# A change to a kernel

A Trainium2 kernel in raw Bass. Each change is traced through the code before it is run; then its result is given, and at the end why.

## The inputs

From the reference program:

~~~python
D_MODEL = 1024
BATCH = 1
SEQ = 512
DEPTH = 2
DEC_BATCH = 1
DEC_SEQ = 32
PAST_LEN = 128
CHUNK = 64
HEAD_DIM = 64
A_HEADS = 4
A_PREV_CHUNKS = 8
A_BAND = A_PREV_CHUNKS * CHUNK
A_REL_CLIP = 128
B_HEADS = 8
B_NOPE = 64
B_ROPE = 32
B_V = 64
B_Q_RANK = 384
B_KV_RANK = 256
ROPE_THETA = 10000.0
MLA_SCALE = (B_NOPE + B_ROPE) ** -0.5
Q_BLOCK = 128
C_HEADS = 4
C_KV_HEADS = 2
C_GROUP = C_HEADS // C_KV_HEADS
C_WINDOW = 128
C_BAND = (C_WINDOW // CHUNK) * CHUNK
T5_BUCKETS = 32
T5_MAX_DIST = 128
A_WIDTH = A_HEADS * HEAD_DIM
B_WIDTH = B_HEADS * B_V
C_WIDTH = C_HEADS * HEAD_DIM
MIX_WIDTH = A_WIDTH + B_WIDTH + C_WIDTH
IN_SIZES = (A_WIDTH, A_WIDTH, A_WIDTH, B_Q_RANK, B_KV_RANK, B_ROPE, C_WIDTH, C_KV_HEADS * HEAD_DIM, C_KV_HEADS * HEAD_DIM)
IN_WIDTH = sum(IN_SIZES)
IN_OFFSETS = tuple(int(o) for o in np.cumsum(IN_SIZES)[:-1])
FFN_HIDDEN = 2816
FFN_RESIDUAL = 0.5
EPS = 1e-6
NEG = -1e30
F32 = jnp.float32
kernel_name = 'hybrid_streaming_encoder_step'
~~~

The reference program's inputs, by name, type and shape:

~~~text
x_prompt: float32 [1, 512, 1024]
x_sample: float32 [1, 32, 1024]
cache_a_k: float32 [2, 1, 128, 4, 64]
cache_a_v: float32 [2, 1, 128, 4, 64]
cache_b_ckv: float32 [2, 1, 128, 256]
cache_b_krope: float32 [2, 1, 128, 32]
cache_c_k: float32 [2, 1, 128, 2, 64]
cache_c_v: float32 [2, 1, 128, 2, 64]
ffn1_norm: float32 [2, 1024]
ffn1_w_gu: float32 [2, 1024, 5632]
ffn1_w_down: float32 [2, 2816, 1024]
mix_norm: float32 [2, 1024]
w_in: float32 [2, 1024, 1952]
a_rel_bias: float32 [2, 257, 4]
b_q_norm: float32 [2, 384]
b_kv_norm: float32 [2, 256]
b_w_uq: float32 [2, 384, 8, 96]
b_w_uk: float32 [2, 256, 8, 64]
b_w_uv: float32 [2, 256, 8, 64]
c_sinks: float32 [2, 4]
t5_bias: float32 [32, 4]
w_out: float32 [2, 1024, 1024]
ffn2_norm: float32 [2, 1024]
ffn2_w_gu: float32 [2, 1024, 5632]
ffn2_w_down: float32 [2, 2816, 1024]
final_norm: float32 [1024]
~~~

## The kernel

This version passes the check below. Parts that the changes do not touch are left out, as marked.

~~~python
import math
from contextlib import ExitStack
import numpy as np
import concourse.bass as bass
from concourse import mybir
DEPTH, D, F = 2, 1024, 2816
SEQ, SAMPLE, PAST = 512, 32, 128
T = SEQ + SAMPLE
TK = T + PAST
HALF = T // 2
KHALF = TK // 2
P = 128
KD = D // P
NH = F // P
CHUNK = 64
CONSTS = 3 * P + CHUNK
HD = 64
AH, BH, CH, CKV = 4, 8, 4, 2
NOPE, ROPE = 64, 32
RQ, RKV = 384, 256
KQ, KKV = RQ // P, RKV // P
# ... lines 22 to 24 left out
MLA_SCALE = (NOPE + ROPE) ** -0.5
QK_SCALE = HD ** -0.5
UP_CHUNKS = 2 * NH
DOWN_SPLIT = (8, 7, 7)
# ... lines 29 to 44 left out
RAW, SPLIT, PAIRS, LEAD = 2, 4, 4, 3
STREAM = DEPTH * CHUNKS + LEAD
assert (STREAM - 1) % RAW == 0 and CHUNKS % SPLIT == 0 and JOBS % PAIRS == 0 and UP_CHUNKS % 4 == 0
W_CQ, W_CKV, W_KR, W_AV, W_CV, W_AK, W_AQ, W_CQC, W_CK = 0, 3, 5, 6, 8, 9, 11, 13, 15
G_MIX, G_FFN2, G_NEXT, G_Q, G_KV, GAINS = 0, KD, 2 * KD, 3 * KD, 3 * KD + KQ, 3 * KD + KQ + KKV
A_W, C_W = 4 * P, 2 * P + 1
S_W = SAMPLE + PAST
BIAS_A, BIAS_C = 0, AH * A_W
BIAS_SA = BIAS_C + CH * C_W
BIAS_SC = BIAS_SA + S_W
BIAS_W = BIAS_SC + S_W + 1
UQ_TILES = BH
M_UQ, M_UV, M_UK = 0, KQ * UQ_TILES * P, KQ * UQ_TILES * P + KKV * BH * HD
MLA_W = M_UK + KKV * 4 * P
QT = SEQ // P
ITEMS_AC = [(t, g, h) for t in range(QT) for g in "AC" for h in range(4)] + [(QT, g, 0) for g in "AC"]
ITEMS_B = [(t, "B", h) for t in range(QT) for h in range(BH)] + [(QT, "B", h) for h in (0, 4)]
ITEMS = ITEMS_AC + ITEMS_B
NI = len(ITEMS)
# ... lines 64 to 71 stand in the diff
    return t + (QT + 1) * (g == "B")
def group_end(n):
# ... lines 74 to 94 stand in the diff
for _i, _prep in enumerate(WIN_PREPS):
    WIN_SLOTS += [("job", WIN_FIRST + _i), _prep]
PREPS = len(WIN_SLOTS) - WIN_CHUNKS
assert len(WIN_SLOTS) % PAIRS == 0 and PREPS == QT + 4
def preps_until(slot):
    return sum(1 for kind, _ in WIN_SLOTS[:slot + 1] if kind != "job")
EXTRA_B = ([("uq", h, half) for h in range(BH) for half in range(2)] + [("uv", i, 0) for i in range(QT + 2)]
           + [("uk", k, half) for k in range(BH // 2) for half in range(2)])
EXTRA_OUT = [("out", m, half) for m in range(KD) for half in range(2)]
EXTRA = EXTRA_B + EXTRA_OUT
# ... lines 105 to 111 stand in the diff
def ends_chunk(e):
    return e >= FIRST_OUT and (e - FIRST_OUT) % PER_CHUNK == PER_CHUNK - 1
def extras_signalled(e):
    return sum(1 for i in range(e + 1) if not ends_chunk(i))
def extra_spare(e):
    return EXTRA_AT[e] >= NI and EXTRA_AT[e] % 2 == 0
def extra_before(e):
    return max((i for i in range(e) if extra_spare(i) == extra_spare(e)), default=None)
def extra_by_vector(e):
    return EXTRA[e][0] in ("uq", "out")
def extras_read(e, vector):
    return sum(1 for i in range(e + 1) if extra_by_vector(i) == vector)
def key_range(n):
    t, g, _ = ITEMS[n]
    first = max(0, t - 1) if g == "C" else 0
    return first * P, (t + 1 - first) * P
def score_width(n):
    t, g, _ = ITEMS[n]
    return (S_W if t == QT else key_range(n)[1]) + (g == "C")
def key_tiles(n):
    return 2 if ITEMS[n][0] == QT else key_range(n)[1] // P
def encoder_program(nc, x_in, w_stream, w_mla, gains_in, first_gain, tables_in, bias_in, consts_in,
# ... lines 134 to 137 left out
    with ExitStack() as ctx:
        def sb(name, shape, dt=f32, stack=ctx):
            return stack.enter_context(nc.sbuf_tensor(name, shape, dt))
        def sem(name):
            return ctx.enter_context(nc.semaphore(name))
# ... lines 143 to 152 left out
        ident, ones, sel, mask = (consts[:, i * P:min((i + 1) * P, CONSTS)] for i in range(4))
# ... lines 154 to 156 left out
        nmx = sb("nmx", [P, NI])
        rs = sb("rs", [P, NI])
        rinv = sb("rinv", [P, NI])
        with ExitStack() as a:
            xg_hi = sb("xg_hi", [P, KD, T], f32r, a)
            xg_lo = sb("xg_lo", [P, KD, T], f32r, a)
# ... lines 163 to 168 left out
        with ExitStack() as a:
            with ExitStack() as e:
                zq = sb("zq", [P, KQ, T], f32, e)
                mla_quv = sb("mla_quv", [P, M_UK], f32, e)
            with ExitStack() as e:
                kb = sb("kb", [P, BH, TK], f32, e)
            sb("place_of_kb", [P, max(KQ * T + M_UK, BH * TK)], f32, a)
            mla_k = sb("mla_k", [P, MLA_W - M_UK], f32, a)
            ckv = sb("ckv", [P, KKV, TK], f32, a)
            tab = sb("tab", [P, T], f32, a)
# ... lines 179 to 185 stand in the diff
                vb = sb("vb", [P, QT + 2, BH * HD], f32, e)
            sb("place_of_vb", [P, (QT + 2) * BH * HD], f32, a)
            aq = sb("aq", [P, 2, T], f32, a)
            ak = sb("ak", [P, 2, TK], f32, a)
            cq = sb("cq", [P, 2, T], f32, a)
            ck = sb("ck", [P, TK], f32, a)
# ... lines 192 to 198 stand in the diff
        banks = ctx.enter_context(nc.psum_tensor("banks", [P, 8, 512], f32))
        def pair(j, width=HALF):
            q = j % PAIRS
            return banks[:, 2 * q:2 * q + 2, 0:width]
        def halves(ap):
            return ap.rearrange("p (a b) -> p a b", a=2)
        S_BANKS, X_BANK, T_BANKS, O_BANKS = (0, 1, 2), 3, (4, 5), (6, 7)
# ... lines 206 to 227 left out
        keys_set = sem("keys_set")
        values_stored = sem("values_stored")
        output_done = sem("output_done")
        input_free = sem("input_free")
        biased = sem("biased")
        prep_done = sem("prep_done")
        prep_act = sem("prep_act")
        extra_done = sem("extra_done")
        extra_act, extra_dve = sem("extra_act"), sem("extra_dve")
        stores, rolled = sem("stores"), sem("rolled")
# ... lines 238 to 248 stand in the diff
        LATE_Y = (5, 6, 7)
        NORMS = 3
        EARLY = 5
        TABLES = 7 * 16
        PL = {output_done: KD // 2, lo_split: CHUNKS, hi_split: CHUNKS, chunk_used: CHUNKS, result_read: JOBS, xg_hi_set: 3 * KD,
              xg_set: 3 * KD, sq_one: 3 * (KD - 1), sq_sum: 3 * KD, norm_summed: NORMS, rms_set: NORMS, rstd_set: NORMS,
              gate_silu: 2 * NH, gate_ready: 2 * NH, h_hi_set: 2 * NH, h_set: 2 * NH, gains_loaded: 16,
              tables_loaded: TABLES, mla_loaded: 32, zsq_one: KQ + KKV - 2, zsq_sum: KQ + KKV, zq_gained: KQ,
              rope_part: 1, latent_rstd: 2, latent_set: KKV, tab_set: 1, keys_set: BH, values_stored: 32,
# ... lines 258 to 266 stand in the diff
            return l * PL[s] + (k + INIT.get(s, 0))
        def alone(eng):
            eng.wait_ge(const_loaded, 16)
        N_UP1, N_WIN, N_UP2 = 0, 1, 2
        block = ctx.enter_context(nc.Block())
        @block.sync
        def _(sp):
# ... lines 274 to 287 left out
        def _(act):
# ... lines 289 to 296 left out
            def gained_hi(l, m, job, column):
                act.wait_ge(result_read, nth(result_read, l, job + m + 1))
                nc.scalar.activation(xg_hi[:, m, :], x[:, m, :], ACT.Copy, scale=column).then_inc(xg_hi_set, 1)
# ... lines 300 to 326 left out
            def prep_result(l, slot):
                kind, k = WIN_SLOTS[slot]
                act.wait_ge(prep_done, nth(prep_done, l, preps_until(slot)))
                rows = SAMPLE if k == QT else P
                if kind == "kv_sum":
                    nc.scalar.activation(halves(gate[:, :]), pair(slot), ACT.Sqrt, bias=epsb[:, 0:1], scale=1.0 / RKV).then_inc(prep_act, 1)
                elif kind == "q_sum":
                    nc.scalar.activation(halves(up[:, :]), pair(slot), ACT.Sqrt, bias=epsb[:, 0:1], scale=1.0 / RQ).then_inc(prep_act, 1)
                elif kind == "key_rope":
                    nc.scalar.activation(halves(kr[:, 0:T]), pair(slot), ACT.Copy).then_inc(prep_act, 1)
                else:
                    nc.scalar.activation(vac[0:rows, k, :], banks[0:rows, 2 * (slot % PAIRS), 0:3 * P], ACT.Copy).then_inc(prep_act, 1)
            def extra_result(l, e):
                kind, k, half = EXTRA[e]
                if EXTRA[e] == ("uv", 0, 0):
                    act.wait_ge(values_stored, nth(values_stored, l, 32))
                act.wait_ge(extra_done, nth(extra_done, l, e + 1))
                rows = SAMPLE if k == QT else P
                if kind == "uv":
                    nc.scalar.activation(vb[0:rows, k, :], banks[0:rows, extra_bank(e), :], ACT.Copy).then_inc(extra_act, 1)
                else:
                    for i in range(2):
                        done = nc.scalar.activation(kb[0:NOPE, 2 * k + i, half * KHALF:(half + 1) * KHALF],
                                                    banks[NOPE * i:NOPE * (i + 1), extra_bank(e), 0:KHALF], ACT.Copy)
                    done.then_inc(extra_act, 1)
# ... lines 352 to 371 stand in the diff
                        e = EXTRA_OF[n]
                        if not extra_by_vector(e):
# ... lines 374 to 385 stand in the diff
                act.dma_start(x[:, k, :], x_in[:, k, :]).then_inc(x_loaded[k], 16)
            act.dma_start(consts[:, :], consts_in).then_inc(const_loaded, 16)
            split_hi(0, 0)
            act.wait_ge(gain_loaded, 16)
            for m in range(KD):
                act.wait_ge(x_loaded[m], 16)
                nc.scalar.activation(xg_hi[:, m, :], x[:, m, :], ACT.Copy, scale=gain0[:, m:m + 1]).then_inc(xg_hi_set, 1)
# ... lines 393 to 399 left out
            with act.Fori(0, DEPTH) as l:
# ... lines 401 to 407 left out
                act.dma_start(ckv[:, :, T:TK], ckv_cache_t[l]).then_inc(tables_loaded, 16)
                act.dma_start(kr[:, T:TK], kr_cache_t[l]).then_inc(tables_loaded, 16)
                act.dma_start(ak[:, :, T:TK], ak_cache_t[l]).then_inc(tables_loaded, 16)
                act.dma_start(ck[:, T:TK], ck_cache_t[l]).then_inc(tables_loaded, 16)
                act.dma_start(vac[:, QT + 1, :], v_cache[l]).then_inc(tables_loaded, 16)
                act.dma_start(mla_quv[:, :], w_mla[l, :, 0:M_UK]).then_inc(mla_loaded, 16)
                act.dma_start(mla_k[:, :], w_mla[l, :, M_UK:MLA_W]).then_inc(mla_loaded, 16)
                for slot, (kind, c) in enumerate(WIN_SLOTS):
                    if kind != "job":
                        prep_result(l, slot)
                        if kind == "key_rope":
                            act.wait_ge(prep_act, nth(prep_act, l, preps_until(slot)))
                            act.dma_start(kr_out[l], kr[0:ROPE, 0:T]).then_inc(stores, 16)
# ... lines 421 to 434 left out
                act.wait_ge(latent_set, nth(latent_set, l, KKV))
# ... lines 436 to 458 left out
        def _(pool):
            def square_and_add(tile, acc, one, total, first):
                if first:
                    nc.gpsimd.tensor_tensor(acc, tile, tile, ALU.mult).then_inc(total[0], 1)
                    return
                pool.wait_ge(*total)
                nc.gpsimd.tensor_tensor(sq[:, :], tile, tile, ALU.mult).then_inc(one[0], 1)
# ... lines 466 to 473 left out
            with pool.Fori(0, DEPTH) as l:
# ... lines 475 to 479 left out
                                       (sq_sum, nth(sq_sum, l, k * KD + m)), m == 0)
                norm(N_UP1, J_DOWN1)
                pool.wait_ge(norm_summed, nth(norm_summed, l, N_WIN + 1))
                for m in range(KQ):
                    pool.wait_ge(result_read, nth(result_read, l, J_WIN + W_CQ + m + 1))
                    square_and_add(zq[:, m, :], up[:, :], (zsq_one, nth(zsq_one, l, m)), (zsq_sum, nth(zsq_sum, l, m)), m == 0)
                for m in range(KKV):
# ... lines 487 to 496 stand in the diff
            for i, m in enumerate(LATE_Y):
                pool.wait_ge(y_gained, i + 1)
                nc.gpsimd.tensor_tensor(x[:, m, :], x[:, m, :], rstd[:, :], ALU.mult).then_inc(y_set[m], 1)
        @block.vector
        def _(dve):
            def split_lo(l, c, i=0):
                w = chunk_width(c)
                dve.wait_ge(hi_split, nth(hi_split, l, i * 4 + (c + 1)))
                nc.vector.scalar_tensor_tensor(w_lo[c % SPLIT][:, 0:w], raw[c % RAW][:, 0:w], 1.0,
                                               w_hi[c % SPLIT][:, 0:w].bitcast(f32), ALU.mult, ALU.subtract).then_inc(lo_split, 1)
            def gained_lo(m, column):
                nc.vector.scalar_tensor_tensor(xg_lo[:, m, :], x[:, m, :], column, xg_hi[:, m, :].bitcast(f32),
                                               ALU.mult, ALU.subtract).then_inc(xg_set, 1)
            def reciprocal_root(l, k):
                dve.wait_ge(rms_set, nth(rms_set, l, k + 1))
                nc.vector.reciprocal(rstd[:, :], rstd[:, :]).then_inc(rstd_set, 1)
                alone(dve)
                dve.wait_ge(rstd_set, nth(rstd_set, l, k + 1))
            def hidden_step(l, which, s, i, hi_tile, lo_tile):
                t = which * NH + s // 2 + 1
                if s % 2 == 0:
                    nc.vector.tensor_tensor(halves(gate[:, :]), pair(s), halves(rstd[:, :]), ALU.mult).then_inc(result_read, 1)
                    dve.wait_ge(gate_silu, nth(gate_silu, l, i * 2 + t))
                    nc.vector.scalar_tensor_tensor(gate[:, :], gate[:, :], 1.0, rstd[:, :], ALU.mult, ALU.mult).then_inc(gate_ready, 1)
                else:
                    dve.wait_ge(gate_ready, nth(gate_ready, l, i * 2 + t))
                    nc.vector.tensor_tensor(halves(up[:, :]), pair(s), halves(gate[:, :]), ALU.mult).then_inc(result_read, 1)
# ... lines 524 to 526 left out
                    nc.vector.scalar_tensor_tensor(lo_tile, up_as(lo_tile), 1.0, hi_tile.bitcast(f32), ALU.mult, ALU.subtract).then_inc(h_set, 1)
            def up_as(tile):
                return up[:, :] if len(tile.shape) == 2 else up[:, :].unsqueeze(1)
            def ffn(l, which):
# ... lines 531 to 543 left out
                for c in range(DOWN_CHUNKS):
                    split_lo(l, c_down + c + LEAD)
                    if c % 3 == 2:
                        m = c // 3
                        dve.wait_ge(chunk_used, nth(chunk_used, l, c_down + c + 1))
                        nc.vector.scalar_tensor_tensor(halves(x[:, m, :]), pair(m), 0.5, halves(x[:, m, :]), ALU.mult, ALU.add).then_inc(result_read, 1)
# ... lines 550 to 557 left out
            def extra_result(l, e):
                kind, k, half = EXTRA[e]
                columns = slice(half * HALF, (half + 1) * HALF)
                if ends_chunk(e):
                    dve.wait_ge(chunk_used, nth(chunk_used, l, WOUT + (e - FIRST_OUT) // PER_CHUNK + 1))
                else:
                    dve.wait_ge(extra_done, nth(extra_done, l, extras_signalled(e)))
                if kind == "uq":
                    nc.vector.tensor_tensor(qb(k, columns), banks[:, extra_bank(e), 0:HALF], tab[:, columns], ALU.mult).then_inc(extra_dve, 1)
                else:
                    nc.vector.scalar_tensor_tensor(x[:, k, columns], banks[:, extra_bank(e), 0:HALF], 1.0, x[:, k, columns],
                                                   ALU.mult, ALU.add).then_inc(extra_dve, 1)
            def items(l):
                for n in range(NI + LAGS):
                    if n < NI:
                        t, g, h = ITEMS[n]
                        w = score_width(n)
                        scores = banks[:, S_BANKS[n % S_RING], 0:w]
                        dve.wait_ge(scored, nth(scored, l, n + 1))
                        if g == "A":
                            b = BIAS_SA if t == QT else BIAS_A + h * A_W + A_W - w
                            nc.vector.tensor_tensor(scores, scores, bias[:, b:b + w], ALU.add).then_inc(biased, 1)
# ... lines 580 to 599 stand in the diff
                        else:
                            k = key_tiles(m)
                            nc.vector.tensor_copy(pts[m % P_RING][:, 0:k, :], bank[:, 0:k * P].rearrange("p (a b) -> p a b", b=P)).then_inc(copied_dve, 1)
                    if n in EXTRA_OF and extra_by_vector(EXTRA_OF[n]):
                        e = EXTRA_OF[n]
                        extra_result(l, e)
                        if ends_chunk(e):
                            split_lo(l, WOUT + SPLIT + (e - FIRST_OUT) // PER_CHUNK)
# ... lines 608 to 634 stand in the diff
            dve.sem_inc(result_read, PAIRS)
            split_lo(0, 0)
            for m in range(KD):
                dve.wait_ge(xg_hi_set, m + 1)
                gained_lo(m, gain0[:, m:m + 1])
                if m == KD - 2:
                    split_lo(0, 1)
            for m in range(EARLY, KD):
                place = gate if m == EARLY else up
                if m > EARLY + 1:
                    dve.wait_ge(late_sq, 2 * (m - EARLY) - 1)
                nc.vector.tensor_tensor(place[:, :], x[:, m, :], x[:, m, :], ALU.mult).then_inc(late_sq, 1)
# ... lines 647 to 650 left out
            with dve.Fori(0, DEPTH) as l:
                ffn(l, 0)
                reciprocal_root(l, N_WIN)
                for slot, (kind, c) in enumerate(WIN_SLOTS):
                    if kind == "kv_sum":
                        dve.wait_ge(prep_act, nth(prep_act, l, preps_until(slot)))
                        nc.vector.reciprocal(gate[:, :], gate[:, :]).then_inc(latent_rstd, 1)
                        dve.wait_ge(latent_rstd, nth(latent_rstd, l, 1))
                        for m in range(KKV):
                            nc.vector.scalar_tensor_tensor(ckv[:, m, 0:T], ckv[:, m, 0:T], gains[:, G_KV + m:G_KV + m + 1], gate[:, :],
                                                           ALU.mult, ALU.mult).then_inc(latent_set, 1)
                    if kind == "key_rope":
                        dve.wait_ge(prep_act, nth(prep_act, l, preps_until(WIN_SLOTS.index(("q_sum", 0)))))
                        nc.vector.reciprocal(up[:, :], up[:, :]).then_inc(latent_rstd, 1)
                        dve.wait_ge(latent_rstd, nth(latent_rstd, l, 2))
                        dve.wait_ge(rope_part, nth(rope_part, l, 1))
                        nc.vector.scalar_tensor_tensor(tab[:, :], tab[:, :], MLA_SCALE, up[:, :], ALU.mult, ALU.mult).then_inc(tab_set, 1)
                        dve.wait_ge(tab_set, nth(tab_set, l, 1))
                    if kind != "job":
# ... lines 670 to 672 left out
                    if c in range(W_AQ, W_AQ + 2) or c in range(W_CQC, W_CQC + 2):
                        place = aq[:, c - W_AQ, :] if c < W_CQC else cq[:, c - W_CQC, :]
                        nc.vector.scalar_tensor_tensor(halves(place), pair(slot), QK_SCALE, halves(rstd[:, :]), ALU.mult, ALU.mult).then_inc(result_read, 1)
                        continue
                    place = (zq[:, c - W_CQ, :] if c < W_CKV else ckv[:, c - W_CKV, 0:T] if c < W_KR else kr[:, 0:T] if c < W_AV
                             else vt[:, c - W_AV, :] if c < W_AK else ak[:, c - W_AK, 0:T] if c < W_AQ else ck[:, 0:T])
                    nc.vector.tensor_tensor(halves(place), pair(slot), halves(rstd[:, :]), ALU.mult).then_inc(result_read, 1)
                    if c == W_KR:
                        dve.wait_ge(tables_loaded, nth(tables_loaded, l, TABLES))
                        dve.wait_ge(result_read, nth(result_read, l, J_WIN + c + 1))
                        nc.vector.scalar_tensor_tensor(kr[:, 0:T], kr[:, 0:T], 1.0, tab[:, :], ALU.mult, ALU.mult).then_inc(rope_part, 1)
                split_lo(l, WOUT + LEAD)
                items(l)
                for m in range(KD):
# ... lines 687 to 690 left out
                    nc.vector.scalar_tensor_tensor(halves(x[:, m, :]), pair(m), 1.0, halves(x[:, m, :]), ALU.mult, ALU.add).then_inc(result_read, 1)
# ... lines 692 to 699 left out
            nc.vector.reciprocal(rstd[:, :], rstd[:, :]).then_inc(rstd_set, 1)
            dve.wait_ge(rstd_set, DEPTH * NORMS + 1)
            for m in range(KD):
                if m not in LATE_Y:
                    nc.vector.scalar_tensor_tensor(x[:, m, :], x[:, m, :], gains[:, G_NEXT + m:G_NEXT + m + 1], rstd[:, :],
                                                   ALU.mult, ALU.mult).then_inc(y_set[m], 1)
        @block.tensor
        def _(pe):
            mm = nc.tensor.matmul
            def tile_products(job, slot, k, hi, lo, first, last):
                wk = slice(k * P, (k + 1) * P)
                steps = [(w_hi, hi), (w_hi, lo), (w_lo, hi)]
                for n, (w, v) in enumerate(steps):
                    for half in range(2):
                        done = mm(banks[:, 2 * (job % PAIRS) + half, 0:HALF], w[slot][:, wk], v[:, half * HALF:(half + 1) * HALF],
                                  start=first and n == 0, stop=last and n == 2)
                return done
            def job8(l, c, j, i=0, first_norm=None, slot=None):
# ... lines 718 to 721 left out
                for k in range(KD):
                    if first_norm is not None:
                        pe.wait_ge(xg_set, nth(xg_set, l, first_norm * KD + k + 1 - KD))
                    done = tile_products(slot, c % SPLIT, k, xg_hi[:, k, :], xg_lo[:, k, :], k == 0, k == KD - 1)
                done.then_inc(chunk_used, 1)
            def sum_of(acc, job):
                for half in range(2):
                    done = mm(banks[:, 2 * (job % PAIRS) + half, 0:HALF], ones, acc[:, half * HALF:(half + 1) * HALF], start=True, stop=True)
# ... lines 730 to 744 left out
            def ffn(l, which):
# ... lines 746 to 750 left out
                with pe.Fori(0, KD // 4) as i:
                    for s in range(4 * len(DOWN_SPLIT)):
                        m, part = divmod(s, len(DOWN_SPLIT))
# ... lines 754 to 760 left out
                        for k in range(k0, k1):
                            done = tile_products(m, s % SPLIT, k - k0, h_hi[:, k, :], h_lo[:, k, :], k == 0, k == NH - 1)
                        done.then_inc(chunk_used, 1)
            def free_pair(l, slot):
                kind, c = WIN_SLOTS[slot - PAIRS]
# ... lines 766 to 769 left out
            def prep_unit(l, slot):
                kind, k = WIN_SLOTS[slot]
                bank = 2 * (slot % PAIRS)
                if kind == "kv_sum":
                    pe.wait_ge(zsq_sum, nth(zsq_sum, l, KQ + KKV))
                    done = sum_of(sqacc, slot)
                elif kind == "q_sum":
                    done = sum_of(up, slot)
                elif kind == "key_rope":
                    pe.wait_ge(rope_part, nth(rope_part, l, 1))
                    for half in range(2):
                        done = mm(banks[:, bank + half, 0:HALF], sel[NOPE:P, :], kr[NOPE:P, half * HALF:(half + 1) * HALF], start=True, stop=True)
                else:
# ... lines 783 to 785 left out
                    for m in range(3):
                        done = nc.tensor.transpose(banks[0:rows, bank, m * P:(m + 1) * P], vt[:, m, k * P:k * P + rows], ident)
                done.then_inc(prep_done, 1)
            def extra_product(l, e):
                kind, k, half = EXTRA[e]
                bank = extra_bank(e)
# ... lines 792 to 797 left out
                if kind == "uq":
                    for c in range(KQ):
                        at = M_UQ + (c * UQ_TILES + k) * P
                        done = mm(banks[:, bank, 0:HALF], mla_quv[:, at:at + P], zq[:, c, half * HALF:(half + 1) * HALF],
                                  start=c == 0, stop=c == KQ - 1)
                elif kind == "uv":
                    rows = SAMPLE if k == QT else P
                    at = k * P if k <= QT else T
                    for c in range(KKV):
                        w = M_UV + c * BH * HD
                        done = mm(banks[0:rows, bank, :], ckv[:, c, at:at + rows], mla_quv[:, w:w + BH * HD], start=c == 0, stop=c == KKV - 1)
                elif kind == "uk":
                    for c in range(KKV):
                        at = (c * 4 + k) * P
                        done = mm(banks[:, bank, 0:KHALF], mla_k[:, at:at + P], ckv[:, c, half * KHALF:(half + 1) * KHALF],
                                  start=c == 0, stop=c == KKV - 1)
                else:
                    o = e - FIRST_OUT
                    c = WOUT + o // PER_CHUNK
                    if o == 0:
                        pe.wait_ge(o_set, nth(o_set, l, QT + 1))
                    if o % PER_CHUNK == 0:
                        pe.wait_ge(lo_split, nth(lo_split, l, c + 1))
                    columns = slice(half * HALF, (half + 1) * HALF)
                    for f in range(KD // 2):
                        wk = slice(((k % 2) * (KD // 2) + f) * P, ((k % 2) * (KD // 2) + f + 1) * P)
                        for step, (w, v) in enumerate(((w_hi, xg_hi), (w_hi, xg_lo), (w_lo, xg_hi))):
                            done = mm(banks[:, bank, 0:HALF], w[c % SPLIT][:, wk], v[:, f, columns],
                                      start=f == 0 and step == 0, stop=f == KD // 2 - 1 and step == 2)
                done.then_inc(chunk_used if ends_chunk(e) else extra_done, 1)
            def output_job(l, m):
# ... lines 829 to 833 left out
                for f in range(KD // 2):
                    k = KD // 2 + f
                    done = tile_products(m, c % SPLIT, (m % 2) * (KD // 2) + f, xg_hi[:, k, :], xg_lo[:, k, :], f == 0, f == KD // 2 - 1)
                    if m == KD - 1 and f < KD // 2 - 1:
                        done.then_inc(input_free, 1)
                done.then_inc(chunk_used if m % 2 == 1 else output_done, 1)
            def scores(l, n):
                t, g, h = ITEMS[n]
                bank = S_BANKS[n % S_RING]
                if t < QT:
                    first, w = key_range(n)
                    q, keys, out = slice(t * P, (t + 1) * P), slice(first, first + w), banks[:, bank, 0:w]
                    if g == "A":
                        r = slice(HD * (h % 2), HD * (h % 2) + HD)
                        done = mm(out, aq[r, h // 2, q], ak[r, h // 2, keys], start=True, stop=True)
                    elif g == "B":
                        mm(out, qb(h, q), kb[:, h, keys], start=True, stop=True)
                        done = mm(banks[:, bank, w - CHUNK:w], ident, mask, start=False, stop=True, skip_group_check=True)
                    else:
                        j, i = divmod(h, CH // CKV)
                        r = slice(HD * j, HD * j + HD)
                        b = BIAS_C + h * C_W + C_W - 1 - w
                        mm(banks[:, bank, 0:w + 1], ident, bias[:, b:b + w + 1], start=True, stop=True)
                        done = mm(out, cq[r, i, q], ck[r, keys], start=False, stop=True, skip_group_check=True)
                else:
                    q, keys = slice(SEQ, T), slice(SEQ, TK)
                    if g == "C":
                        mm(banks[:, bank, 0:S_W + 1], ident, bias[:, BIAS_SC:BIAS_SC + S_W + 1], start=True, stop=True)
                    for i in range(4):
                        out = banks[SAMPLE * i:SAMPLE * (i + 1), bank, 0:S_W]
                        if g == "A":
                            r = slice(HD * (i % 2), HD * (i % 2) + HD)
                            done = mm(out, aq[r, i // 2, q], ak[r, i // 2, keys], start=True, stop=True)
                        elif g == "B":
                            done = mm(out, qb(h + i, q), kb[:, h + i, keys], start=True, stop=True)
                        else:
                            j, k = divmod(i, CH // CKV)
# ... lines 871 to 898 stand in the diff
                    return vb[0:rows, row, HD * h:HD * h + HD]
                at = HD * h if g == "A" else AH * HD + HD * (h // (CH // CKV))
                return vac[0:rows, row, at:at + HD]
# ... lines 902 to 949 stand in the diff
                first_jobs(l, WIN, J_WIN, N_WIN)
                for slot in range(PAIRS, len(WIN_SLOTS)):
                    kind, c = WIN_SLOTS[slot]
                    free_pair(l, slot)
                    if kind == "job":
                        job8(l, WIN + c, J_WIN + c, slot=slot)
                    else:
# ... lines 957 to 960 left out
                pe.wait_ge(latent_set, nth(latent_set, l, KKV))
# ... lines 962 to 966 left out
                pe.wait_ge(o_set, nth(o_set, l, GROUPS))
# ... lines 968 to 979 left out
def output_places(g, part, bank):
    f = 4 * (g // (QT + 1))
    t = g % (QT + 1)
    rows = P if t < QT else SAMPLE
    return part[:, f:f + 4, t * P:t * P + rows], bank.rearrange("p (a b) -> p a b", b=P)[:, :, 0:rows]
# ... lines 985 to 990 left out
def kernel(**inputs):
# ... lines 992 to 994 left out
    def stream():
# ... lines 996 to 999 left out
        for l in range(DEPTH):
            for up0, down0, gu, down in ((UP1, DOWN1, "ffn1_w_gu", "ffn1_w_down"), (UP2, DOWN2, "ffn2_w_gu", "ffn2_w_down")):
# ... lines 1002 to 1005 left out
                for part, n in enumerate(DOWN_SPLIT):
                    k = sum(DOWN_SPLIT[:part])
                    out[l, down0 + part:down0 + DOWN_CHUNKS:len(DOWN_SPLIT), :, :n * P] = d[:, :, k:k + n].reshape(KD, P, n * P)
# ... lines 1009 to 1012 left out
            c_q = w[:, at[6]:at[7]].reshape(D, CKV, CH // CKV, HD).transpose(0, 2, 1, 3).reshape(D, -1)
# ... lines 1014 to 1017 left out
            b0, c0 = AH * HD, (AH + BH) * HD
            for start, rows in ((WOUT, np.concatenate([w[:b0], w[c0:]], 0)), (WOUT + OUT_CHUNKS // 2, w[b0:c0])):
                tiles = rows.reshape(KD // 2, P, KD // 2, 2, P).transpose(2, 1, 3, 0, 4)
# ... lines 1021 to 1089 left out
        return nc.dram_tensor(name, shape, mybir.dt.float32, kind="ExternalOutput").ap()
# ... lines 1091 to 1103 left out
    y, ak, av, ckv, kr, ck, cv = (rows(n) for n in ("y_out", "ak_out", "av_out", "ckv_out", "kr_out", "ck_out", "cv_out"))
# ... lines 1105 to 1112 left out
~~~

## The check

Each version is built for the chip and then run in the instruction-level simulator with its race detector on. The run must end, and the outputs must be finite and agree with the reference within bounds. A version can fail by a data race, a semaphore race, a deadlock, NaN or inf, wrong values, a read of memory that it has not written, or a refusal by the build. The simulator fills memory that was never written with NaN and refuses most reads of bytes that still belong to an earlier tile.

## Change 1, to the kernel above

~~~diff
--- before.py
+++ after.py
@@ -64,8 +64,8 @@
 FIRST_B = len(ITEMS_AC)
 GROUPS = 2 * (QT + 1)
 S_RING, T_RING, P_RING = 3, 2, 3
-TR_LAG, PV_LAG, OT_LAG = 3, 4, 5
-LAGS = OT_LAG
+TR_LAG, PV_LAG = 3, 4
+LAGS = PV_LAG
 assert S_RING == TR_LAG and (NI - 1) % S_RING < 2
 def item_group(n):
     t, g, _ = ITEMS[n]
@@ -74,21 +74,10 @@
     return item_group(n) if n + 1 == NI or item_group(n + 1) != item_group(n) else None
 def place_in_group(n):
     return n - min(m for m in range(NI) if item_group(m) == item_group(n))
-def attention_units():
-    units = []
-    for n in range(NI + LAGS):
-        if 0 <= n - TR_LAG < NI:
-            units.append(("P", n - TR_LAG))
-        if 0 <= n - OT_LAG < NI and group_end(n - OT_LAG) is not None:
-            units.append(("O", group_end(n - OT_LAG)))
-    return units
-UNITS = attention_units()
-UNIT_OF = {u: i for i, u in enumerate(UNITS)}
-def by_vector(u):
-    kind, n = UNITS[u]
+def by_vector(n):
     return n % 2 == 0 or ITEMS[n][0] == QT
-def copies(u, vector):
-    return sum(1 for i in range(u + 1) if UNITS[i][0] == "P" and by_vector(i) == vector)
+def copies(n, vector):
+    return sum(1 for i in range(n + 1) if by_vector(i) == vector)
 WIN_FIRST = 8
 WIN_PREPS = [("kv_sum", 0), ("q_sum", 0), ("key_rope", 0)] + [("value_rows", i) for i in range(QT + 1)]
 WIN_SLOTS = [("job", c) for c in range(WIN_FIRST)]
@@ -105,7 +94,7 @@
 FIRST_OUT = len(EXTRA_B)
 PER_CHUNK = 4
 AT_END = 4
-EXTRA_AT = (list(range(1, 1 + FIRST_OUT)) + list(range(FIRST_B + OT_LAG, FIRST_B + OT_LAG + len(EXTRA_OUT) - AT_END))
+EXTRA_AT = (list(range(1, 1 + FIRST_OUT)) + list(range(FIRST_B + PV_LAG + 1, FIRST_B + PV_LAG + 1 + len(EXTRA_OUT) - AT_END))
             + list(range(NI, NI + AT_END)))
 EXTRA_OF = {n: e for e, n in enumerate(EXTRA_AT)}
 assert len(EXTRA_AT) == len(EXTRA)
@@ -179,7 +168,7 @@
             kr = sb("kr", [P, TK], f32, a)
             probs = [sb(f"probs{i}", [P, 512], f32, a) for i in range(P_RING)]
             pts = [sb(f"pts{i}", [P, 4, P], f32, a) for i in range(P_RING)]
-            onat = [sb(f"onat{i}", [P, 512], f32, a) for i in range(2)]
+            diag = [sb(f"diag{i}", [P, P], f32, a) for i in range(P_RING)]
             with ExitStack() as e:
                 vt = sb("vt", [P, 3, T], f32, e)
             with ExitStack() as e:
@@ -192,7 +181,7 @@
             vac = sb("vac", [P, QT + 2, 3 * P], f32, a)
             bias = sb("bias", [P, BIAS_W], f32, a)
         sb("place_of_h", [P, max(2 * NH * T, 4 * T + 3 * TK + (QT + 2) * 3 * P + BIAS_W + max(KQ * T + M_UK, BH * TK)
-                                 + MLA_W - M_UK + T + (KKV + 1) * TK + (2 * P_RING + 2) * 512 + (QT + 2) * BH * HD)])
+                                 + MLA_W - M_UK + T + (KKV + 1) * TK + P_RING * (2 * 512 + P) + (QT + 2) * BH * HD)])
         def qb(h, columns):
             part, tile = divmod(h, BH // 2)
             return q_place[:, part, KD // 2 + tile, columns]
@@ -238,11 +227,10 @@
         scored = sem("scored")
         max_set = sem("max_set")
         probs_set = sem("probs_set")
-        probs_inv, probs_normed = sem("probs_inv"), sem("probs_normed")
+        sum_inv, diag_set = sem("sum_inv"), sem("diag_set")
         transposed = sem("transposed")
         copied_act, copied_dve = sem("copied_act"), sem("copied_dve")
         head_done = sem("head_done")
-        o_inv, o_scaled = sem("o_inv"), sem("o_scaled")
         o_hi_set, o_set = sem("o_hi_set"), sem("o_set")
         y_gained, y_stored = sem("y_gained"), sem("y_stored")
         y_set = [sem(f"y_set{m}") for m in range(KD)]
@@ -258,9 +246,9 @@
               input_free: KD // 2 - 1, biased: AH * QT + 1, prep_done: PREPS, prep_act: PREPS,
               extra_done: extras_signalled(len(EXTRA) - 1), extra_act: extras_read(len(EXTRA) - 1, False),
               extra_dve: extras_read(len(EXTRA) - 1, True), stores: 4 * 16,
-              scored: NI, max_set: NI, probs_set: NI, probs_inv: 4, probs_normed: 4, transposed: len(UNITS),
-              copied_act: copies(len(UNITS) - 1, False), copied_dve: copies(len(UNITS) - 1, True), head_done: NI,
-              o_inv: GROUPS - 2, o_scaled: GROUPS, o_hi_set: GROUPS, o_set: GROUPS}
+              scored: NI, max_set: NI, probs_set: NI, sum_inv: NI, diag_set: NI, transposed: NI,
+              copied_act: copies(NI - 1, False), copied_dve: copies(NI - 1, True), head_done: NI,
+              o_hi_set: GROUPS, o_set: GROUPS}
         INIT = {lo_split: RAW, chunk_used: SPLIT, result_read: PAIRS, xg_hi_set: KD, xg_set: KD,
                 sq_one: EARLY - 1, sq_sum: EARLY + 1}
         def nth(s, l, k):
@@ -352,20 +340,19 @@
             def items(l):
                 for n in range(NI + LAGS):
                     m = n - TR_LAG
-                    if 0 <= m < NI and not by_vector(UNIT_OF["P", m]):
-                        u = UNIT_OF["P", m]
-                        act.wait_ge(transposed, nth(transposed, l, u + 1))
+                    if 0 <= m < NI and not by_vector(m):
+                        act.wait_ge(transposed, nth(transposed, l, m + 1))
                         if m >= P_RING:
                             act.wait_ge(head_done, nth(head_done, l, m - P_RING + 1))
                         k = key_tiles(m)
                         nc.scalar.activation(pts[m % P_RING][:, 0:k, :],
-                                             banks[:, T_BANKS[u % T_RING], 0:k * P].rearrange("p (a b) -> p a b", b=P),
+                                             banks[:, T_BANKS[m % T_RING], 0:k * P].rearrange("p (a b) -> p a b", b=P),
                                              ACT.Copy).then_inc(copied_act, 1)
                     if n < NI:
                         w = score_width(n)
                         act.wait_ge(max_set, nth(max_set, l, n + 1))
                         if n >= P_RING:
-                            act.wait_ge(transposed, nth(transposed, l, UNIT_OF["P", n - P_RING] + 1))
+                            act.wait_ge(transposed, nth(transposed, l, n - P_RING + 1))
                         nc.scalar.activation(probs[n % P_RING][:, 0:w], banks[:, S_BANKS[n % S_RING], 0:w], ACT.Exp,
                                              bias=nmx[:, n:n + 1], accum_out=rs[:, n:n + 1]).then_inc(probs_set, 1)
                     if n in EXTRA_OF:
@@ -374,12 +361,11 @@
                             extra_result(l, e)
                         elif ends_chunk(e):
                             split_hi(l, WOUT + SPLIT + (e - FIRST_OUT) // PER_CHUNK)
-                    m = n - OT_LAG
+                    m = n - PV_LAG
                     if 0 <= m < NI and group_end(m) is not None:
                         g = group_end(m)
-                        u = UNIT_OF["O", g]
-                        act.wait_ge(transposed, nth(transposed, l, u + 1))
-                        part, bank = output_places(g, xg_hi, banks[:, T_BANKS[u % T_RING], :])
+                        act.wait_ge(head_done, nth(head_done, l, m + 1))
+                        part, bank = output_places(g, xg_hi, banks[:, O_BANKS[g % 2], :])
                         nc.scalar.activation(part, bank, ACT.Copy).then_inc(o_hi_set, 1)
             act.dma_start(gain0[:, :], first_gain).then_inc(gain_loaded, 16)
             for k in range(0, KD, 2):
@@ -487,10 +473,21 @@
                     pool.wait_ge(result_read, nth(result_read, l, J_WIN + W_CKV + m + 1))
                     square_and_add(ckv[:, m, 0:T], sqacc[:, :], (zsq_one, nth(zsq_one, l, KQ - 1 + m)),
                                    (zsq_sum, nth(zsq_sum, l, KQ + m)), m == 0)
-                pool.wait_ge(extra_done, nth(extra_done, l, EXTRA.index(("uk", 0, 0))))
-                for h in range(BH):
-                    nc.gpsimd.tensor_tensor(kb[NOPE:P, h, :], kr[NOPE:P, :],
-                                            ones[NOPE:P, 0:1].to_broadcast([P - NOPE, TK]), ALU.mult).then_inc(keys_set, 1)
+                uk = EXTRA.index(("uk", 0, 0))
+                for n in range(NI):
+                    h = n - (FIRST_B - BH - 2)
+                    if 0 < h <= BH:
+                        pool.wait_ge(keys_set, nth(keys_set, l, h))
+                    pool.wait_ge(sum_inv, nth(sum_inv, l, n + 1))
+                    if n >= P_RING:
+                        pool.wait_ge(transposed, nth(transposed, l, n - P_RING + 1))
+                    nc.gpsimd.tensor_tensor(diag[n % P_RING][:, :], ident, rinv[:, n:n + 1].to_broadcast([P, P]), ALU.mult).then_inc(diag_set, 1)
+                    if 0 <= h < BH:
+                        if h == 0:
+                            pool.wait_ge(extra_done, nth(extra_done, l, uk))
+                        pool.wait_ge(diag_set, nth(diag_set, l, n + 1))
+                        nc.gpsimd.tensor_tensor(kb[NOPE:P, h, :], kr[NOPE:P, :],
+                                                ones[NOPE:P, 0:1].to_broadcast([P - NOPE, TK]), ALU.mult).then_inc(keys_set, 1)
                 norm(N_WIN, J_OUT)
                 norm(N_UP2, J_DOWN2)
             pool.wait_ge(rstd_set, DEPTH * NORMS + 1)
@@ -580,20 +577,15 @@
                             dve.wait_ge(biased, nth(biased, l, 1 + sum(1 for i in range(n) if ITEMS[i][1] == "A")))
                         nc.vector.tensor_reduce(nmx[:, n:n + 1], scores, AX, ALU.max, negate=True).then_inc(max_set, 1)
                     m = n - 1
-                    if 0 <= m < NI and ITEMS[m][0] == QT:
-                        i = sum(1 for k in range(m) if ITEMS[k][0] == QT)
+                    if 0 <= m < NI:
                         dve.wait_ge(probs_set, nth(probs_set, l, m + 1))
-                        nc.vector.reciprocal(rinv[:, m:m + 1], rs[:, m:m + 1]).then_inc(probs_inv, 1)
-                        dve.wait_ge(probs_inv, nth(probs_inv, l, i + 1))
-                        p = probs[m % P_RING][:, 0:S_W]
-                        nc.vector.tensor_scalar(p, p, rinv[:, m:m + 1], None, ALU.mult).then_inc(probs_normed, 1)
+                        nc.vector.reciprocal(rinv[:, m:m + 1], rs[:, m:m + 1]).then_inc(sum_inv, 1)
                     m = n - TR_LAG
-                    if 0 <= m < NI and by_vector(UNIT_OF["P", m]):
-                        u = UNIT_OF["P", m]
-                        dve.wait_ge(transposed, nth(transposed, l, u + 1))
+                    if 0 <= m < NI and by_vector(m):
+                        dve.wait_ge(transposed, nth(transposed, l, m + 1))
                         if m >= P_RING:
                             dve.wait_ge(head_done, nth(head_done, l, m - P_RING + 1))
-                        bank = banks[:, T_BANKS[u % T_RING], :]
+                        bank = banks[:, T_BANKS[m % T_RING], :]
                         if ITEMS[m][0] == QT:
                             nc.vector.tensor_copy(pts[m % P_RING][0:SAMPLE, 0, :], bank[0:SAMPLE, 0:P])
                             nc.vector.tensor_copy(pts[m % P_RING][:, 1, :], bank[:, P:2 * P]).then_inc(copied_dve, 1)
@@ -608,27 +600,9 @@
                     m = n - PV_LAG
                     if 0 <= m < NI and group_end(m) is not None:
                         g = group_end(m)
-                        dve.wait_ge(head_done, nth(head_done, l, m + 1))
-                        if g >= 2:
-                            dve.wait_ge(transposed, nth(transposed, l, UNIT_OF["O", g - 2] + 1))
-                        bank = banks[:, O_BANKS[g % 2], :]
-                        if ITEMS[m][0] < QT:
-                            first = m - 7
-                            i = g if g < QT else g - 1
-                            nc.vector.reciprocal(rinv[:, first:m + 1], rs[:, first:m + 1]).then_inc(o_inv, 1)
-                            dve.wait_ge(o_inv, nth(o_inv, l, i + 1))
-                            nc.vector.tensor_tensor(onat[g % 2][:, :].rearrange("p (a b) -> p a b", b=HD),
-                                                    bank.rearrange("p (a b) -> p a b", b=HD),
-                                                    rinv[:, first:m + 1].unsqueeze(2).to_broadcast([P, 8, HD]), ALU.mult).then_inc(o_scaled, 1)
-                        else:
-                            nc.vector.tensor_copy(onat[g % 2][0:SAMPLE, :], bank[0:SAMPLE, :]).then_inc(o_scaled, 1)
-                    m = n - OT_LAG
-                    if 0 <= m < NI and group_end(m) is not None:
-                        g = group_end(m)
-                        u = UNIT_OF["O", g]
                         dve.wait_ge(o_hi_set, nth(o_hi_set, l, g + 1))
-                        part, bank = output_places(g, xg_lo, banks[:, T_BANKS[u % T_RING], :])
-                        hi_part, _ = output_places(g, xg_hi, banks[:, T_BANKS[u % T_RING], :])
+                        part, bank = output_places(g, xg_lo, banks[:, O_BANKS[g % 2], :])
+                        hi_part, _ = output_places(g, xg_hi, banks[:, O_BANKS[g % 2], :])
                         nc.vector.tensor_tensor(part, bank, hi_part.bitcast(f32), ALU.subtract).then_inc(o_set, 1)
             nc.vector.memset(epsb[:, :], EPS).then_inc(eps_set, 1)
             dve.sem_inc(lo_split, RAW)
@@ -871,28 +845,19 @@
                             r = slice(HD * j, HD * j + HD)
                             done = mm(out, cq[r, k, q], ck[r, keys], start=False, stop=True, skip_group_check=True)
                 done.then_inc(scored, 1)
-            def free_transposing_bank(l, u):
-                if u >= T_RING:
-                    kind, n = UNITS[u - T_RING]
-                    if kind == "O":
-                        pe.wait_ge(o_set, nth(o_set, l, n + 1))
-                    elif by_vector(u - T_RING):
-                        pe.wait_ge(copied_dve, nth(copied_dve, l, copies(u - T_RING, True)))
-                    else:
-                        pe.wait_ge(copied_act, nth(copied_act, l, copies(u - T_RING, False)))
-            def transpose_probs(l, n):
-                u = UNIT_OF["P", n]
-                free_transposing_bank(l, u)
-                bank = T_BANKS[u % T_RING]
+            def normed_transposes(l, n):
+                m = n - T_RING
+                if m >= 0:
+                    copied = copied_dve if by_vector(m) else copied_act
+                    pe.wait_ge(copied, nth(copied, l, copies(m, by_vector(m))))
+                pe.wait_ge(diag_set, nth(diag_set, l, n + 1))
+                bank, p, d = T_BANKS[n % T_RING], probs[n % P_RING], diag[n % P_RING]
                 if ITEMS[n][0] == QT:
-                    i = sum(1 for k in range(n) if ITEMS[k][0] == QT)
-                    pe.wait_ge(probs_normed, nth(probs_normed, l, i + 1))
-                    nc.tensor.transpose(banks[0:SAMPLE, bank, 0:P], probs[n % P_RING][:, 0:SAMPLE], ident)
-                    done = nc.tensor.transpose(banks[:, bank, P:2 * P], probs[n % P_RING][:, SAMPLE:S_W], ident)
+                    mm(banks[0:SAMPLE, bank, 0:P], p[:, 0:SAMPLE], d[:, :], start=True, stop=True)
+                    done = mm(banks[:, bank, P:2 * P], p[:, SAMPLE:S_W], d[:, :], start=True, stop=True)
                 else:
-                    pe.wait_ge(probs_set, nth(probs_set, l, n + 1))
                     for k in range(key_tiles(n)):
-                        done = nc.tensor.transpose(banks[:, bank, k * P:(k + 1) * P], probs[n % P_RING][:, k * P:(k + 1) * P], ident)
+                        done = mm(banks[:, bank, k * P:(k + 1) * P], p[:, k * P:(k + 1) * P], d[:, :], start=True, stop=True)
                 done.then_inc(transposed, 1)
             def value_tile(g, h, row, rows):
                 if g == "B":
@@ -902,48 +867,39 @@
             def times_values(l, n):
                 t, kind, h = ITEMS[n]
                 g = item_group(n)
-                u = UNIT_OF["P", n]
-                copied = copied_dve if by_vector(u) else copied_act
-                pe.wait_ge(copied, nth(copied, l, copies(u, by_vector(u))))
+                copied = copied_dve if by_vector(n) else copied_act
+                pe.wait_ge(copied, nth(copied, l, copies(n, by_vector(n))))
                 if g >= 2:
-                    pe.wait_ge(o_scaled, nth(o_scaled, l, g - 2 + 1))
+                    pe.wait_ge(o_set, nth(o_set, l, g - 2 + 1))
                 bank = O_BANKS[g % 2]
                 i0 = place_in_group(n)
+                def place(i, columns):
+                    return banks[HD * (i % 2):HD * (i % 2) + HD, bank, P * (i // 2):P * (i // 2) + columns]
                 if t < QT:
-                    out = banks[:, bank, HD * i0:HD * i0 + HD]
                     tiles = key_tiles(n)
                     for k in range(tiles):
                         row = key_range(n)[0] // P + k
-                        done = mm(out, pts[n % P_RING][:, k, :], value_tile(kind, h, row, P), start=k == 0, stop=k == tiles - 1)
+                        done = mm(place(i0, P), value_tile(kind, h, row, P), pts[n % P_RING][:, k, :], start=k == 0, stop=k == tiles - 1)
                 else:
                     for i in range(4):
-                        out = banks[0:SAMPLE, bank, HD * (4 * i0 + i):HD * (4 * i0 + i + 1)]
                         q = slice(SAMPLE * i, SAMPLE * (i + 1))
-                        mm(out, pts[n % P_RING][:, 1, q], value_tile(kind, h + i, QT + 1, P), start=True, stop=False)
-                        done = mm(out, pts[n % P_RING][0:SAMPLE, 0, q], value_tile(kind, h + i, QT, SAMPLE), start=False, stop=True)
+                        out = place(4 * i0 + i, SAMPLE)
+                        mm(out, value_tile(kind, h + i, QT + 1, P), pts[n % P_RING][:, 1, q], start=True, stop=False)
+                        done = mm(out, value_tile(kind, h + i, QT, SAMPLE), pts[n % P_RING][0:SAMPLE, 0, q], start=False, stop=True)
                 done.then_inc(head_done, 1)
-            def transpose_outputs(l, g):
-                u = UNIT_OF["O", g]
-                free_transposing_bank(l, u)
-                pe.wait_ge(o_scaled, nth(o_scaled, l, g + 1))
-                for k in range(4):
-                    done = nc.tensor.transpose(banks[:, T_BANKS[u % T_RING], k * P:(k + 1) * P], onat[g % 2][:, k * P:(k + 1) * P], ident)
-                done.then_inc(transposed, 1)
             def items(l):
                 for n in range(NI + LAGS):
                     if n == FIRST_B:
                         pe.wait_ge(keys_set, nth(keys_set, l, BH))
                         pe.wait_ge(extra_act, nth(extra_act, l, PL[extra_act]))
                     if 0 <= n - TR_LAG < NI:
-                        transpose_probs(l, n - TR_LAG)
+                        normed_transposes(l, n - TR_LAG)
                     if n < NI:
                         scores(l, n)
                     if n in EXTRA_OF:
                         extra_product(l, EXTRA_OF[n])
                     if 0 <= n - PV_LAG < NI:
                         times_values(l, n - PV_LAG)
-                    if 0 <= n - OT_LAG < NI and group_end(n - OT_LAG) is not None:
-                        transpose_outputs(l, group_end(n - OT_LAG))
             pe.sem_inc(chunk_used, SPLIT)
             with pe.Fori(0, DEPTH) as l:
                 ffn(l, 0)
~~~

### Trace

**Step 1, inventory in diff order.**
- Constants: OT_LAG goes and LAGS becomes 4. UNITS goes, so `by_vector` and `copies` index items.
- EXTRA_AT: start `FIRST_B + PV_LAG + 1`.
- SBUF: `onat` (2 x 512) goes, `diag` (3 x [P,P]) comes, and the `place_of_h` sum is edited.
- Semaphores: probs_inv, probs_normed, o_inv and o_scaled go. sum_inv and diag_set come, with NI per layer.
- ScalarE: copies use T_BANKS[m % 2]; output highs read O_BANKS[g % 2] at lag 4.
- Pool: one diag per item, with the eight `kb` fills interleaved.
- VectorE: a reciprocal per item; output lows read O_BANKS.
- TensorE: `mm` with diag replaces the transposes; the value product is turned round; `transpose_outputs` goes.

**Step 2, numbers.** ITEMS_AC has 4 x 8 + 2 = 34, so FIRST_B = 34. ITEMS_B has 32 + 2, so NI = 68. GROUPS = 10. The loops run n = 0..71. EXTRA_AT is 1..30, then 39..50, then 68..71, which is 30 + 12 + 4 = 46 = 30 + 16 extras. The last, 71, is still inside the shorter loop. The old start was also 39. The assert gives 67 % 3 = 1 < 2.

**Step 3, space.** Old ring total: 8 x 512 = 4096 elements. New: 3 x (1024 + 128) = 3456, which equals probs 1536 + pts 1536 + diag 384. The region does not grow.

**Step 4, arithmetic of the new transpose.** `mm(out, p[:, k*P:(k+1)*P], d)` gives p.T @ diag(rinv), element [key, query] = p[query, key] * rinv[query]. That is the normalised transpose. Sample items: lhsT [128, 32] gives out [32, 128], and lhsT [128, 128] gives columns 128:256. The copies read exactly bank[0:32, 0:P] and bank[:, P:2P]. Can 0 * rinv be NaN? nmx is the negated row maximum, so the exp sum is about one or more and rinv is finite. All 128 rows are live, since a sample item stacks 4 x 32. The C sink column enters rs but no key tile, as its softmax needs.

**Step 5, arithmetic of the outputs.** lhsT is value [keys, 64], rhs is pts [keys, 128], out is [64, 128] at partitions 64*(i%2), columns 128*(i//2). The removed path transposed columns 128k..128k+127 of onat, that is heads 2k and 2k+1, into the same places. Group 0 holds A0..A3, C0..C3 with i0 = 0..7, filling all 128 partitions and 512 columns. Group 4 has i0 = 0, 1, so 4*i0+i = 0..7, each 32 columns wide; `output_places` reads `[:, :, 0:rows]` with rows = 32. Every byte read was written. Normalisation now occurs in pts for all items, and neither output reader divides again.

**Step 6, has_written bits.** Could a start clear an open sum? The Trainium skill's PSUM page says it clears the bank on the written quadrants. Heads run one after another: item n finishes its k loop before the next start, and the sample pair (start=True, then False) is adjacent. Only closed groups lose bits, and their data stays. In T_BANKS every product is a complete one. Start partitions 0 and 64, and row start 0 for both operands, are legal positions.

**Step 7, score ring.** TensorE writes S bank n%3 after `normed_transposes(n-3)`, which no longer waits probs_set. It waits diag_set n-2; Pool incremented that after `wait_ge(sum_inv, ...)`, and VectorE incremented sum_inv after waiting probs_set n-2. So exp n-3 has finished with the bank, and the same chain covers the read of probs. At n = 68 spare extra use follows the product of item 65, which rests on that chain too. The `extra_bank` body is left out.

**Step 8, diag, rinv and probs rings.** Pool at n = 3 waits transposed 3-3+1 = 1, the product of item 0 that read diag[0]. Item 67 waits transposed 65, which read slot 64%3 = 1 = 67%3. rinv column n is read after sum_inv n+1. ScalarE exp n waits transposed n-2 before reusing probs. In the next layer the first sum_inv follows that layer's scores, hence all old products. diag overlays h: its first write follows scored 1, which follows the FFN matmuls in TensorE order. ident reaches Pool after VectorE's `alone(dve)` wait on const_loaded, through sum_inv. Both inputs are SBUF fp32, legal on Pool.

**Step 9, T and pts rings.** Item n uses T bank n%2 and waits for the copy of n-2. For n = 34, m = 32 is a sample item by vector: copies(32, True) counts 0, 2, ..., 32 = 17. For n = 35, m = 33 gives 18. Odd item 31 gives copies(31, False) = 16. Each semaphore has one incrementing engine, and the counts rise in issue order. pts slot m%3 waits head_done m-2, the product of item m-3.

**Step 10, O banks.** ScalarE waits head_done m+1 at the group end, reads bank g%2, and increments o_hi_set; VectorE waits that before reading the same bank, so those two never meet. TensorE moves to the other bank and for g >= 2 waits o_set g-1, covering groups 0..g-2. Group 9 starts at item 66 and waits for group 7, ended at item 57. After the items TensorE waits o_set GROUPS. B outputs land where `qb` keeps queries: group 5 overwrites columns 0:128 only after head_done of item 41, and all eight scores of t = 0 precede that matmul in TensorE's in-order stream.

**Step 11, Pool's kb fills.** h = n - 24, so fills sit at n = 24..31. At h = 0 Pool waits extra_done 22, meaning e = 0..21 (16 uq, 6 uv), all readers of zq and mla_quv under kb. Extra 21 is issued at n = 22, before scored 25. At n = 32 Pool waits keys_set 8. TensorE's keys_set 8 wait at 34 needs the fill of n = 31, which needs sum_inv 32 and transposed 29, both before iteration 34. ScalarE's uk writes touch partitions 0:64, Pool's 64:128.

**Step 12, is there a cycle?** TensorE iteration n needs diag of n-3. That needs VectorE iteration n-2, exp n-3 and the product of n-6. VectorE iteration n needs scored n+1 and exp n-1. ScalarE exp n needs max n and the product of n-3, issued before scores(n). At a group end ScalarE n waits for times_values(n-4) in TensorE n, which needs copies of iteration n-1; VectorE n then waits for ScalarE n. The first extra output at 39 needs o_set 5, given in VectorE iteration 33+4 = 37. Tail: n = 70 needs diag 67 from VectorE iteration 68; group 9 closes at 71. Every dependence points backwards.

**Step 13, weighing.** No fault was found. The riskiest access is the reuse of the score bank and probs without a direct probs_set wait, closed by `pe.wait_ge(diag_set, nth(diag_set, l, n + 1))` through sum_inv. The left-out bank-freeing lines remain unseen. The forecast is a pass.

Verdict before the run: it passes the check (chance of passing: 88 in 100).

### Result

The version passed the check.

## Why change 1 passed

A near version failed with a data race:

~~~text
RaceCondition: Serialization hazard (Pool instruction with Q7 core 4 reading SBUF partitions 64-79 then Pool instruction with Q7 core 0 reading SBUF partitions 64-79): the earlier instruction is Pool instruction #65 and engine Pool is only synchronized with Pool instructions through #63 when the current instruction issues; two Q7 cores both reading, or both writing, the same 16 SBUF partitions at the same time can corrupt data and hang the Pool engine (seen on trn2 hardware). Make the Pool engine wait for the earlier instruction's completion before it issues the current one.
Earlier instruction:
[cut]
~~~

From that version to this one:

~~~diff
--- before.py
+++ after.py
@@ -476,12 +476,15 @@
                 uk = EXTRA.index(("uk", 0, 0))
                 for n in range(NI):
+                    h = n - (FIRST_B - BH - 2)
+                    if 0 < h <= BH:
+                        pool.wait_ge(keys_set, nth(keys_set, l, h))
                     pool.wait_ge(sum_inv, nth(sum_inv, l, n + 1))
                     if n >= P_RING:
                         pool.wait_ge(transposed, nth(transposed, l, n - P_RING + 1))
                     nc.gpsimd.tensor_tensor(diag[n % P_RING][:, :], ident, rinv[:, n:n + 1].to_broadcast([P, P]), ALU.mult).then_inc(diag_set, 1)
-                    h = n - (FIRST_B - BH)
                     if 0 <= h < BH:
                         if h == 0:
                             pool.wait_ge(extra_done, nth(extra_done, l, uk))
+                        pool.wait_ge(diag_set, nth(diag_set, l, n + 1))
                         nc.gpsimd.tensor_tensor(kb[NOPE:P, h, :], kr[NOPE:P, :],
                                                 ones[NOPE:P, 0:1].to_broadcast([P - NOPE, TK]), ALU.mult).then_inc(keys_set, 1)
~~~

The weak place is Pool's stream, where two instruction shapes now alternate. The `diag` product starts at partition 0. The fill `kb[NOPE:P, h, :]` starts at partition 64. The deciding rule comes from the message: two Q7 cores must not both read, or both write, the same 16 partitions at once. Cores are counted from the operand's start partition, so core 4 serves partitions 64-79 in the first shape and core 0 serves them in the second. The Trainium skill's GPSIMD page adds that consecutive Pool instructions are no barrier between cores; its own case is a read of another core's write.

The near version had neither wait between the two shapes. Its message names core 4 reading 64-79, then core 0 reading 64-79, with Pool synchronized only through #63 while #65 is the earlier one. The pair is likely a `diag` product followed by a fill.

Here `pool.wait_ge(diag_set, nth(diag_set, l, n + 1))` stands before each fill, n = 24..31. Then `pool.wait_ge(keys_set, nth(keys_set, l, h))` stands before the next `diag` product, n = 25..32, h = 1..8. Both directions are closed. The start also moved from `FIRST_B - BH` to two items earlier. That leaves items 32 and 33 between the last fill and TensorE's `keys_set` wait at `FIRST_B`; what the two waits do without this move is not run.

On a chip. No chip run of this version is shown, and a pass in the simulator leaves that open.

The trace in hindsight. The forecast was right, but the trace never tested the hazard that this pass depends on. Step 11 came nearest: it placed the fills at n = 24..31 and noted "At n = 32 Pool waits keys_set 8", yet it weighed only the fills' data and their deadline at 34. It never asked which core serves partitions 64-79, and never mentioned the `diag_set` wait before a fill. Step 13 named the score bank and probs as riskiest instead. Steps 7 and 13 left the bodies of `extra_bank` and the bank-freeing lines open; the pass settles those for the simulator only.

To carry over. When a change interleaves Pool instructions whose operands start at different partitions, count the Q7 cores from each start and, where different cores would both read, or both write, the same 16 partitions, require a completion wait or an explicit drain in both directions between the two shapes, even where they only read the same partitions.
